# A change to a kernel

A Trainium2 kernel in Tile. Each change is traced through the code before it is run; then its result is given, and at the end why.

## The inputs

From the reference program:

~~~python
D_MODEL = 1024
BATCH = 1
SEQ = 512
DEPTH = 1
F32 = jnp.float32
CHUNK = 64
N_BRANCH = 4
BRANCH_WIDTH = D_MODEL
EPS = 1e-6
SSM_HEAD_DIM = 64
SSM_HEADS = BRANCH_WIDTH // SSM_HEAD_DIM
SSM_GROUPS = 4
SSM_STATE = 128
SSM_CONV = 4
SSM_XBC = BRANCH_WIDTH + 2 * SSM_GROUPS * SSM_STATE
LRU_BLOCKS = 16
LRU_BLOCK = BRANCH_WIDTH // LRU_BLOCKS
LRU_CONV = 4
LRU_C = 8.0
RET_HEADS = 8
RET_QK_DIM = 64
RET_V_DIM = BRANCH_WIDTH // RET_HEADS
RET_QK = RET_HEADS * RET_QK_DIM
ROPE_BASE = 10000.0
RWKV_HEAD = 64
RWKV_HEADS = BRANCH_WIDTH // RWKV_HEAD
RWKV_W_LORA = 64
RWKV_A_LORA = 64
RWKV_G_LORA = 128
RWKV_IN = 3 * BRANCH_WIDTH + RWKV_W_LORA + RWKV_A_LORA + RWKV_G_LORA
RWKV_LN_EPS = 64e-5
D_FF = 256 * ((8 * D_MODEL // 3 + 255) // 256)
FFN_CONV = 3
IN_SPLITS = (BRANCH_WIDTH, SSM_XBC, SSM_HEADS,
             BRANCH_WIDTH, BRANCH_WIDTH,
             RET_QK, RET_QK, BRANCH_WIDTH, BRANCH_WIDTH,
             RWKV_IN,
             N_BRANCH * D_MODEL)
def setup_inputs(seed=0):
    out = dict(first_inputs(seed))
    for name, value in second_inputs(seed + 1).items():
        if name != "x":
            out[name + "_2"] = value
    return out
def setup_inputs(seed=0):
    import zlib
    import numpy as np
    out = dict(_drawn_inputs(seed))
    spreads = {}
    factors = {'mix_norm_2': 8.0,
     'w_in_2': 5.684,
     'a_cmp_pos_k_2': 8.0,
     'a_cmp_w1_k_2': 8.0,
     'a_cmp_w2_k_2': 8.0,
     'a_cmp_pos_v_2': 8.0,
     'a_cmp_w1_v_2': 8.0,
     'a_cmp_w2_v_2': 8.0,
     'b_sinks_2': 64.0,
     'c_q_norm_2': 8.0,
     'c_w_q_up_2': 8.0,
     'c_kv_norm_2': 8.0,
     'c_w_kv_up_2': 8.0,
     'w_branch_gate_2': 8.0,
     'w_branch_a_2': 7.421,
     'w_branch_b_2': 8.0,
     'w_branch_c_2': 8.0,
     'w_out_2': 5.061,
     'ffn_norm_2': 52.82,
     'ple_norm_2': 64.0,
     'w_ple_gate_2': 39.464,
     'p_2': 8.0,
     'w_ple_proj_2': 8.0}
    for name, (base, spread) in spreads.items():
        noise = np.random.default_rng([zlib.crc32(name.encode()), seed]).standard_normal(out[name].shape)
        drawn = base * np.exp(spread * noise) if base else spread * noise
        out[name] = __import__('jax').numpy.asarray(drawn.astype(out[name].dtype))
    for name, factor in factors.items():
        out[name] = (out[name] * factor).astype(out[name].dtype)
    return out
~~~

## The kernel

This version passes the check below. Parts that the changes do not touch are left out, as marked.

~~~python
# ... lines 1 to 3 stand in the diff
import concourse.tile as tile
from concourse import mybir
from concourse.masks import make_identity
from concourse._compat import with_exitstack
F32 = mybir.dt.float32
F32R = mybir.dt.float32r
I32 = mybir.dt.int32
AF = mybir.ActivationFunctionType
ALU = mybir.AluOpType
AX = mybir.AxisListType
PSUM = bass.MemoryType.PSUM
DRAM = bass.MemoryType.DRAM
P = 128
S = 512
D = 1024
KC = D // P
EPS = 1e-6
# ... lines 21 to 27 stand in the diff
def _param_layout():
    sizes = [
        ("norm_mix", 8), ("ssm_conv_w", 64), ("ssm_conv_b", 16), ("ssm_norm", 8), ("ssm_d", 8),
        ("lru_conv_w", 32), ("lru_conv_b", 8), ("lru_b_a", 8), ("lru_b_i", 8), ("lru_lam", 8),
        ("ret_norm", 8), ("rwkv_mu", 26), ("rwkv_w0", 8), ("rwkv_a0", 8), ("rwkv_k_k", 8),
        ("rwkv_k_a", 8), ("rwkv_r_k", 8), ("rwkv_ln_w", 8), ("rwkv_ln_b", 8), ("norm_ffn", 8),
        ("ffn_conv_w", 132), ("ffn_conv_b", 44), ("norm_final", 8),
        ("mix_norm_2", 16), ("ffn_norm_2", 16), ("ple_norm_2", 16), ("c_q_norm_2", 4),
        ("c_kv_norm_2", 4), ("final_norm_2", 8),
    ]
    out, c = {}, 0
    for n, w in sizes:
        out[n] = (c, w)
        c += w
    return out, c
PAR, NPAR = _param_layout()
CON = {}
_c = 0
for _n, _w in (("bdones", 128), ("maskb", 128), ("maskk", 128), ("causal", 128), ("scanm", 512),
               ("cos", 512), ("sin", 512)):
    CON[_n] = (_c, _w)
    _c += _w
NCON = _c
CON2 = {}
_c = 0
for _n, _w in (("cneg", 128), ("bneg", 256), ("cm01", 128), ("cmneg", 128), ("freq", 4)):
    CON2[_n] = (_c, _w)
    _c += _w
NCON2 = _c
class Unit:
    def __init__(self, b, pool, T, n, sc, keys, mask, mw, v, out, gate=None, sink=None, add=False, done=None):
        self.__dict__.update(locals())
    def scores(self):
        b, n = self.b, self.n
        pt = b.psum()
        for lo, hi, prods in self.keys:
            for i, (q, k) in enumerate(prods):
                b.mm(pt[:, lo * n:hi * n], q, k, start=i == 0, stop=i == len(prods) - 1)
        self.s = pt[:, :self.T * n].rearrange("p (t n) -> p t n", t=self.T)
    def softmax(self):
        b, n, T, s, nc = self.b, self.n, self.T, self.s, self.b.nc
        d = s[:, :, n - self.mw:]
        b.add(d, d, b.con2[self.mask][:, None].to_broadcast([P, T, self.mw]))
        mx, sm = b.t2("a2", T), b.t2("a2", T)
        nc.vector.tensor_reduce(mx, s, axis=AX.X, op=ALU.max)
        if self.sink is None:
            b.ts(mx, mx, -self.sc)
        else:
            b.ts(mx, mx, self.sc)
            b.tt(mx, mx, self.sink, ALU.max)
            es = b.t2("a2", T)
            b.sub(es, self.sink, mx)
            b.ts(mx, mx, -1.0)
            b.act(es, es, AF.Exp)
        self.P = b.pt_(self.pool, "P")
        for t in range(T):
            b.act(self.P[:, t * n:(t + 1) * n], s[:, t], AF.Exp, bias=mx[:, t:t + 1], scale=self.sc,
                  accum=sm[:, t:t + 1])
        if self.sink is not None:
            b.add(sm, sm, es)
        nc.vector.reciprocal(sm, sm)
        if self.gate is not None:
            b.mul(sm, sm, self.gate)
        self.coef = sm
    def transposes(self):
        b, w = self.b, self.T * self.n
        pt = b.psum()
        for k in range(w // P):
            b.nc.tensor.transpose(pt[:, k * P:(k + 1) * P], self.P[:, k * P:(k + 1) * P], b.ident)
        self.PT = b.pt_(self.pool, "PT")
        b.act(self.PT[:, :w], pt[:, :w], AF.Copy)
    def values(self):
        b, T = self.b, self.T
        po = b.plt()
        nb = self.n // P
        for t in range(T):
            for k in range(nb):
                b.mm(po[:, 64 * t:64 * t + 64], self.PT[:, (t * nb + k) * P:(t * nb + k + 1) * P], self.v[t][k],
                     start=k == 0, stop=k == nb - 1)
        if self.add:
# ... lines 108 to 114 left out
class B:
    def __init__(self, ctx, tc, ap):
# ... lines 117 to 119 left out
        self.wr = e(tc.tile_pool(name="wr", bufs=NWR))
        self.wh = e(tc.tile_pool(name="wh", bufs=3))
        self.tiny = e(tc.tile_pool(name="tiny", bufs=4))
        self.hp = e(tc.tile_pool(name="hp", bufs=1))
        self.pj = e(tc.tile_pool(name="pj", bufs=2, space=PSUM))
        self.ps = e(tc.tile_pool(name="ps", bufs=4, space=PSUM))
        self.pl = e(tc.tile_pool(name="pl", bufs=2, space=PSUM))
        self.dr = e(tc.tile_pool(name="dr", bufs=1, space=DRAM))
        self.n = 0
    def name(self, s):
        self.n += 1
        return f"{s}{self.n}"
# ... lines 132 to 137 left out
    def mm(self, out, lhsT, rhs, start=True, stop=True):
# ... lines 139 to 159 left out
        return self.pj.tile([P, S], F32, tag="pj", name=self.name("pj"))
# ... lines 161 to 170 left out
        raw = self.wr.tile([P, 1024], F32, tag="wr", name=self.name("wr"))
        self.dma(raw[:, :n], src)
        hi = self.wh.tile([P, 1024], F32R, tag="whi", name=self.name("whi"))
        lo = self.wh.tile([P, 1024], F32R, tag="wlo", name=self.name("wlo"), bufs=2)
# ... lines 175 to 177 left out
        (wh, wl), (xh, xl) = ws, xs
        self.mm(out, wh, xh, start=first, stop=False)
        self.mm(out, wh, xl, start=False, stop=False)
        self.mm(out, wl, xh, start=False, stop=last)
# ... lines 182 to 188 left out
    def proj(self, src, x, kc=KC, m=P):
        return self.pmm(self.wtile(src, kc * m), 0, x, kc, m)
# ... lines 191 to 259 left out
    def new_h(self):
        self.h = tuple([self.hp.tile([P, S], F32R, tag=t, name=self.name(t), bufs=KC) for _ in range(KC)]
                       for t in ("hhi", "hlo"))
    def first_norm(self):
        self.new_h()
        with self.tc.tile_pool(name="n1", bufs=1) as pool:
            xt = pool.tile([P, KC, S], F32, name="xt0")
            acc = pool.tile([P, S], F32, name="xacc")
            row = pool.tile([P, S], F32, name="xrow")
            for c in range(KC):
                self.dma(xt[:, c], self.ap["xT"][c])
            for c in range(KC):
# ... lines 272 to 278 left out
            for c in range(KC):
# ... lines 280 to 283 left out
    def rwkv_setup(self, pool):
# ... lines 285 to 302 left out
        for i in range(2):
# ... lines 304 to 309 left out
            self.bd.append(t)
# ... lines 311 to 315 left out
    def rwkv_lora(self, pool):
        t = self.mix(pool, self.proj(self.w1(0), self.h), 24, "mr", 2)
        self.act(self.twl[:64], t[:64], AF.Tanh)
        self.act(self.tal[64:], t[64:], AF.Copy)
        t = self.mix(pool, self.proj(self.w1(1), self.h), 25, "mr", 2)
        self.act(self.sg, t, AF.Tanh, scale=0.5)
        self.ts(self.sg, self.sg, 0.5, 0.5, ALU.mult, ALU.add)
    def rwkv_proj(self, pool, p):
        out = []
        for i, tag in enumerate(("mr", "mk", "mv")):
            ps = self.proj(self.w1(2 + 3 * p + i), self.h)
            out.append(self.mix(pool, ps, 8 * i + p, tag, 2))
# ... lines 328 to 451 left out
    def rwkv_scan_setup(self, pool):
        self.zb = []
        for i in range(2):
# ... lines 455 to 458 left out
            self.zb.append(t)
# ... lines 460 to 510 left out
    def rwkv_out(self, pool, p, o, y):
# ... lines 512 to 534 left out
        pg = self.psum()
        self.mm(pg, self.g2[:, p * P:(p + 1) * P], self.sg)
        self.mul(t, t, pg)
        self.dma(y[p], t)
    def conv4(self, pool, ps, w, n, ch, b, tag, bufs=2, taps=4):
# ... lines 540 to 545 left out
    def lru(self, pool, c, y):
        nc = self.nc
        e = lambda tag, bufs=1: pool.tile([P, S], F32, tag=tag, name=self.name(tag), bufs=bufs)
        ps = self.proj(self.w1(26 + 2 * c + 1), self.h)
# ... lines 550 to 573 left out
        pg = self.proj(self.w1(26 + 2 * c), self.h)
        g = e("lg")
        self.act(g, pg, AF.Square, scale=math.sqrt(0.044715))
        self.stt(g, g, 1.0, pg, ALU.add, ALU.mult)
        self.act(g, g, AF.Tanh, scale=GC)
        self.stt(g, g, 1.0, pg, ALU.add, ALU.mult)
# ... lines 580 to 583 left out
    def silu_gate(self, pool, ps, tag, tmp, bufs=1):
# ... lines 585 to 590 left out
    def ssm_setup(self, pool, tmp):
        nc, dr = self.nc, self.dr
        pt = self.proj(self.ap["w_dt"], self.h, m=16)
# ... lines 594 to 657 left out
    def ssm_conv(self, pool, i, ch, tag, bufs):
        ps = self.proj(self.w1(i), self.h)
# ... lines 660 to 665 left out
    def ssm_group(self, pool, g, y):
# ... lines 667 to 685 left out
        xs.append(self.ssm_conv(pool, base + 3, 2 * g + 1, "sx", 2))
# ... lines 687 to 708 left out
        for j in range(2):
# ... lines 710 to 731 left out
            z = self.silu_gate(pool, self.proj(self.w1(base + 4 + j), self.h), "sz", ("stmp", 2))
# ... lines 733 to 741 left out
    def rope(self, pool, ps, cos, sin, half, rows, tag, bufs=1, tmp=(("ropr", 1), ("rops", 1))):
# ... lines 743 to 755 left out
    def stack(self, pool, src, e, tag, bufs=1):
# ... lines 757 to 761 left out
    def dup(self, pool, src, e, tag, bufs=1):
# ... lines 763 to 770 left out
    def ret_pair(self, pool, j, y):
# ... lines 772 to 774 left out
        q = self.rope(pool, self.proj(self.w1(base), self.h), self.con["cos"], self.con["sin"], 32, P, "rq")
        yield
        k = self.rope(pool, self.proj(self.w1(base + 1), self.h), self.con["cos"], self.con["sin"], 32, P, "rk")
# ... lines 778 to 781 left out
        for b in range(4):
            o = pv[b // 2][:, (b % 2) * 256:(b % 2) * 256 + 256]
            for kc in range(KC):
                wh, wl = wv[kc // 4]
                ws = slice((kc % 4) * 256, (kc % 4 + 1) * 256)
                self.mm3(o, (self.h[0][kc][:, blk(b)], self.h[1][kc][:, blk(b)]), (wh[:, ws], wl[:, ws]),
                         kc == 0, kc == KC - 1)
# ... lines 789 to 792 left out
        for e in range(2):
# ... lines 794 to 829 left out
            g = self.silu_gate(pool, self.proj(self.w1(base + 2 + e), self.h), "rg", ("rops", 1))
# ... lines 831 to 833 left out
    def new_y(self, pool):
        return tuple([pool.tile([P, S], F32R, tag=t, name=self.name(t), bufs=KC) for _ in range(KC)]
                     for t in ("yh", "yl"))
    def branch(self, pool, m, y, norm=None):
        yh, yl = self.new_y(pool)
        for c in range(KC):
# ... lines 840 to 846 left out
        for j in range(KC):
            pg = self.proj(self.ap["w_gate"][m * KC + j], self.h)
            th = pool.tile([P, S], F32, tag="gth", name=self.name("gth"), bufs=2)
            self.act(th, pg, AF.Tanh, scale=0.5)
            pb = self.proj(self.ap["w_branch"][m * KC + j], (yh, yl))
# ... lines 852 to 869 left out
    def spill(self):
        return self.dr.tile([KC, P, S], F32, name=self.name("xs"))
    def out_proj(self, pool, w, m, xres, gain, g0, tag="xr", bufs=4):
# ... lines 873 to 875 left out
        for j in range(KC):
            po = self.proj(w[j], m)
# ... lines 878 to 884 left out
    def ffn(self, up, down, conv, pool, done):
        groups = ((0, 8), (8, 16), (16, 22))
        t2 = lambda tag, bufs=2: pool.tile([P, S], F32, tag=tag, name=self.name(tag), bufs=bufs)
        xa = [pool.tile([P, S], F32, tag="xa", name=self.name("xa"), bufs=KC) for _ in range(KC)]
        fw, fb = PAR["ffn_conv_w"][0], PAR["ffn_conv_b"][0]
        def ups(q):
            lo, hi = groups[q]
            g = tuple([pool.tile([P, S], F32R, tag=t, name=self.name(t), bufs=16) for _ in range(lo, hi)]
                      for t in ("gh", "gl"))
            for c in range(lo, hi):
                pv = self.proj(up[2 * c], self.h)
# ... lines 896 to 899 left out
                pg = self.proj(up[2 * c + 1], self.h)
                z = t2("fg")
                self.mul(z, pg, self.row)
# ... lines 903 to 913 left out
        def downs(q, g):
            lo, hi = groups[q]
            for j in range(KC):
                pt = self.proj(down[j][:, lo * P:hi * P], g, kc=hi - lo)
# ... lines 918 to 928 left out
    def mid_norm(self, pool, xa, acc):
# ... lines 930 to 934 left out
        for c in range(KC):
# ... lines 936 to 939 left out
    def block1(self, dbg=None):
        tc = self.tc
        ys = [self.dr.tile([KC, P, S], F32, name=f"y{m}") for m in range(4)]
        self.first_norm()
        def drain(g):
            for _ in g:
                pass
        def chain(gs):
            for g in gs:
                yield from g
        def weave(main, fill, ratio):
            n, live = 0.0, True
            for _ in main:
                n += 1.0 / ratio
                while live and n >= 1.0:
                    live = next(fill, self) is not self
                    n -= 1.0
            return fill
        with tc.tile_pool(name="r1", bufs=1) as pool, tc.tile_pool(name="lr", bufs=1) as lp:
# ... lines 959 to 961 left out
            for p in range(8):
# ... lines 963 to 965 left out
                drain(self.rwkv_core(pool, p, *cur))
                drain(self.lru(lp, p, ys[1]))
        with tc.tile_pool(name="sm", bufs=1) as sp, ExitStack() as st:
# ... lines 969 to 971 left out
            rp = st.enter_context(tc.tile_pool(name="rt", bufs=1))
            fill = chain([f for g in range(4) for f in (self.ssm_group(sp, g, ys[0]), self.ret_pair(rp, g, ys[2]))])
            inv = self.rwkv_inverse(ip)
            drain(weave(inv, fill, 1.2))
            drain(fill)
            ssrow = self.cp1.tile([P, S], F32, name="ssrow")
            self.rstd_rows(self.ssacc, ssrow)
        with tc.tile_pool(name="bp", bufs=1) as bp:
            self.xp = bp
            self.merged = [self.xp.tile([P, S], F32, tag="x", name=self.name("mg"), bufs=KC) for _ in range(KC)]
            with tc.tile_pool(name="r2", bufs=1) as pool:
                self.rwkv_scan_setup(pool)
                fill = chain([self.branch(bp, 0, ys[0], ("ssm_norm", ssrow)), self.branch(bp, 1, ys[1]),
                              self.branch(bp, 2, ys[2])])
                def scans():
                    for pp in range(4):
# ... lines 988 to 990 left out
                        os = [pool.tile([P, 8, 64], F32, tag="o", name=self.name("o"), bufs=2) for _ in prs]
# ... lines 992 to 1003 left out
                drain(weave(scans(), fill, 1.0))
                drain(fill)
            drain(self.branch(bp, 3, ys[3]))
            mh, ml = self.new_y(bp)
            for c in range(KC):
                self.split(mh[c], ml[c], self.merged[c], scale=0.5)
            self.out_proj(bp, self.ap["w_out"], (mh, ml), self.ap["xT"], "norm_ffn", 0)
        with tc.tile_pool(name="ff", bufs=1) as pool:
            acc = pool.tile([P, S], F32, name="acc1")
            xa = []
            def done(j, x):
                self.norm_in(pool, j, x, None, acc)
                xa.append(x)
# ... lines 1017 to 1037 left out
    def rope_tables(self, tmp):
# ... lines 1039 to 1047 left out
        for _ in range(3):
            q = 2.0 ** (math.floor(math.log2(rest)) - 9)
            parts.append(math.floor(rest / q) * q)
            rest -= parts[-1]
        parts.append(rest)
# ... lines 1053 to 1076 left out
    def rope_load(self, pool, n, row):
        out = []
        for d in self.rope_t[n]:
# ... lines 1080 to 1083 left out
            out.append(t)
# ... lines 1085 to 1128 left out
            w = self.wr.tile([P, 1024], F32, tag="wr", name=self.name("wr"))
# ... lines 1130 to 1145 left out
    def attn_a_setup(self, pool, i):
# ... lines 1147 to 1149 left out
        pj = lambda c: self.proj(wi(c), self.h)
# ... lines 1151 to 1179 left out
        for g in range(2):
            kd.append([pool.tile([P, 2, S], F32R, tag="kd", name=self.name("kd"), bufs=4) for _ in range(2)])
# ... lines 1182 to 1188 left out
        for t in range(2):
            a["v"].append(self.to_tokens(pool, self.row_evac(pool, pj(4 + t)), "vN", bufs=4))
            yield
        ms = self.row_evac(pool, self.proj(self.ap["w_misc"][i], self.h, m=64), "ms", 1, rows=64)
# ... lines 1193 to 1199 left out
        for c in range(4):
            a["q"].append(self.rope2(pool, pj(6 + c), self.csr, 32, "qr", 4))
# ... lines 1202 to 1209 left out
    def units(self, seq):
        seq = iter(seq)
        q = []
        while True:
            u = next(seq, None)
# ... lines 1215 to 1219 left out
            q.append(u)
# ... lines 1221 to 1223 left out
            if len(q) > 3:
                w = q.pop(0)
# ... lines 1226 to 1230 left out
    def new_on(self, pool):
        return [pool.tile([P, S], F32, tag="oN", name=self.name("oN"), bufs=4) for _ in range(4)]
    def o_chunk(self, oN, o, c):
        pt = self.psum()
        for j in range(4):
            self.nc.tensor.transpose(pt[:, j * P:(j + 1) * P], oN[j][:, c * P:(c + 1) * P], self.ident)
        self.split(o[0][c], o[1][c], pt)
    def attn_a(self, pool, o):
# ... lines 1239 to 1241 left out
        oN = self.new_on(pool)
        for j in range(4):
# ... lines 1244 to 1267 left out
            self.act(oN[j], po, AF.Copy)
            yield
        def seq():
            for c in range(4):
                for e in range(2):
                    h, g = 2 * c + e, c // 2
                    q = self.stack(pool, a["q"][c], e, "qs", 2)
                    for j in range(4):
                        n = P * (j + 1)
                        for ts in (((0, 1),) if j < 2 else ((0,), (1,))):
# ... lines 1278 to 1280 left out
                            yield Unit(self, pool, len(ts), n, sc, [(0, len(ts), keys)], "cneg", P,
                                       [[a["v"][t][:, b, 64 * g:64 * g + 64] for b in range(j + 1)] for t in ts],
                                       oN[j][:, 64 * h:64 * h + 64], gate=a["g"][:, j, 3 * h + 1 + ts[0]:3 * h + 2 + ts[-1]],
                                       add=True, done=(lambda c=c: self.o_chunk(oN, o, c)) if last else None)
        yield from self.units(seq())
    def attn_b_setup(self, pool, i):
        w = self.ap["w_in2"]
        pj = lambda c: self.proj(w[i * 20 + c], self.h)
        b = {}
        k = self.rope2(pool, pj(10), self.csr, 32)
        b["kd"] = [[pool.tile([P, S], F32R, tag="bk", name=self.name("bk"), bufs=4) for _ in range(2)]
                   for g in range(2)]
        for g in range(2):
            self.dup_into(*b["kd"][g], k, g)
        yield
        b["v"] = self.to_tokens(pool, self.row_evac(pool, pj(11)), "vN", bufs=4)
        yield
        b["q"] = []
        for c in range(4):
            b["q"].append(self.dr.tile([P, S], F32, name=self.name("dq")))
            self.dma(b["q"][c], self.rope2(pool, pj(12 + c), self.csr, 32))
            yield
        self.Bb = b
    def attn_b(self, pool, i, o):
# ... lines 1305 to 1307 left out
        oN = self.new_on(pool)
        def seq():
            for c in range(4):
# ... lines 1311 to 1314 left out
                for j in range(4):
# ... lines 1316 to 1319 left out
                    yield Unit(self, pool, 2, n, sc, keys, "bneg" if j else "cneg", n, [v, v],
                               oN[j][:, c * P:(c + 1) * P],
                               sink=self.sink[:, 8 * i + 2 * c:8 * i + 2 * c + 2],
                               done=(lambda c=c: self.o_chunk(oN, o, c)) if j == 3 else None)
        yield from self.units(seq())
    def attn_c_setup(self, pool, i):
        w = self.ap["w_in2"]
        pj = lambda c: self.proj(w[i * 20 + c], self.h)
        c_ = {}
        kp, sw = self.A["kpe"], pool.tile([P, S], F32, tag="rb", name=self.name("rb"), bufs=2)
        for a in range(2):
            self.dma(sw[32 + 16 * a:48 + 16 * a], kp[48 - 16 * a:64 - 16 * a])
        cos, sin = self.csr32 = self.rope_load(pool, "32", None)
        r = slice(32, 64)
        self.mul(kp[r], kp[r], cos[r])
        self.mul(sw[r], sw[r], sin[r])
        self.add(kp[r], kp[r], sw[r])
        c_["kpe"] = kp
        for n, c0, gn in (("q", 16, "c_q_norm_2"), ("k", 18, "c_kv_norm_2")):
            xs, sq = [], []
            for u in range(2):
                x = self.row_evac(pool, pj(c0 + u))
                sq.append(pool.tile([P, S], F32, tag="rb", name=self.name("rb"), bufs=2))
                self.act(sq[u], x, AF.Square)
                xs.append(x)
                yield
            row = self.w2(pool)
            self.rstd_rows(sq, row, 256)
            hi, lo = [], []
            for u in range(2):
                self.stt(xs[u], xs[u], self.par(gn, 2 * i + u), row)
                hi.append(pool.tile([P, S], F32R, tag="c%sh" % n, name=self.name("ch"), bufs=2))
                lo.append(pool.tile([P, S], F32R, tag="c%sl" % n, name=self.name("cl"), bufs=2))
                self.split(hi[u], lo[u], xs[u])
            c_[n] = (hi, lo)
            yield
        c_["pe"] = []
        for c in range(2):
            c_["pe"].append(self.dr.tile([P, S], F32, name=self.name("dpe")))
            self.dma(c_["pe"][c], self.rope2(pool, self.proj(self.ap["w_qup"][6 * i + 3 * c + 2], c_["q"], 2),
                                             self.csr32, 16))
            yield
        self.C = c_
    def attn_c(self, pool, i, o):
        nc, a = self.nc, self.C
        sc = 96 ** -0.5
        blk = lambda b: slice(b * P, (b + 1) * P)
        wv = self.wtile(self.ap["w_kvv"][i])
        vN = [pool.tile([P, S], F32, tag="vN", name=self.name("cvN"), bufs=4) for _ in range(4)]
        for b in range(4):
            pt = self.psum()
            for u in range(2):
                s = slice(u * S, (u + 1) * S)
                self.mm3(pt, (a["k"][0][u][:, blk(b)], a["k"][1][u][:, blk(b)]), (wv[0][:, s], wv[1][:, s]),
                         u == 0, u == 1)
            self.act(vN[b], pt, AF.Copy)
        kf = []
        for e in range(2):
            t = [pool.tile([P, S], F32R, tag="bk", name=self.name("kf"), bufs=4) for _ in range(2)]
            self.act(t[0][64:96], a["kpe"][32:64], AF.Copy)
            self.tt(t[1][64:96], a["kpe"][32:64], t[0][64:96].bitcast(F32), ALU.subtract)
            kf.append(t)
        yield
        oN = self.new_on(pool)
        def seq():
            for c in range(4):
                if c % 2 == 0:
                    pe = pool.tile([P, S], F32, tag="qs", name=self.name("pe"), bufs=2)
                    self.dma(pe, a["pe"][c // 2])
                qn = self.proj(self.ap["w_qup"][6 * i + 3 * (c // 2) + c % 2], a["q"], 2)
                kn = self.proj(self.ap["w_kvk"][4 * i + c], a["k"], 2)
                for e in range(2):
                    h = 2 * c + e
                    q = slice(64 * e, 64 * e + 64)
                    r = slice(32 * (h % 4), 32 * (h % 4) + 32)
                    qf = [pool.tile([P, S], F32R, tag="qr", name=self.name("qf"), bufs=4) for _ in range(2)]
                    self.act(qf[0][:64], qn[q], AF.Copy)
                    self.tt(qf[1][:64], qn[q], qf[0][:64].bitcast(F32), ALU.subtract)
                    self.act(qf[0][64:96], pe[r], AF.Copy)
                    self.tt(qf[1][64:96], pe[r], qf[0][64:96].bitcast(F32), ALU.subtract)
                    k = kf[e]
                    self.act(k[0][:64], kn[q], AF.Copy)
                    self.tt(k[1][:64], kn[q], k[0][:64].bitcast(F32), ALU.subtract)
                    for j in range(4):
                        n = P * (j + 1)
                        keys = [(qf[x][:96, blk(j)], k[y][:96, :n]) for x, y in ((0, 0), (0, 1), (1, 0))]
                        yield Unit(self, pool, 1, n, sc, [(0, 1, keys)], "cneg", P,
                                   [[vN[b][:, 64 * h:64 * h + 64] for b in range(j + 1)]],
                                   oN[j][:, 64 * h:64 * h + 64],
                                   done=(lambda c=c: self.o_chunk(oN, o, c)) if e == 1 and j == 3 else None)
        yield from self.units(seq())
# ... lines 1411 to 1433 stand in the diff
        with tc.tile_pool(name="cp2", bufs=1) as self.cp2:
            self.block2_consts()
            for i in range(2):
                self.layer2(i, i == 1)
    def weave(self, main, fill, ratio):
        n, live = 0.0, True
        for _ in main:
            n += 1.0 / ratio
            while live and n >= 1.0:
                live = next(fill, self) is not self
                n -= 1.0
    def layer2(self, i, last):
        tc = self.tc
        drain, chain = _drain, _chain
# ... lines 1448 to 1470 stand in the diff
        with tc.tile_pool(name="ff2", bufs=1) as pool:
            acc = pool.tile([P, S], F32, name=self.name("acc2_"))
            xa = []
            def done(j, x):
                if j == 0:
                    self.new_h()
                self.norm_in(pool, j, x, self.par("ple_norm_2", 8 * i + j), acc)
                xa.append(x)
            self.ffn(self.ap["ffn_up2"][44 * i:44 * i + 44], self.ap["ffn_down2"][8 * i:8 * i + 8], False, pool, done)
            self.new_row(acc)
            pt = pool.tile([P, 2, S], F32, name=self.name("pT"))
            self.dma(pt, self.ap["pT"][i])
            ph = [pool.tile([P, S], F32R, tag="gh", name=self.name("ph"), bufs=16) for _ in range(2)]
            pl = [pool.tile([P, S], F32R, tag="gl", name=self.name("pl"), bufs=16) for _ in range(2)]
            for u in range(2):
                self.split(ph[u], pl[u], pt[:, u])
            acc3 = pool.tile([P, S], F32, name=self.name("acc3_"))
            h = self.h
            if not last:
                self.x = self.spill()
                self.new_h()
            for j in range(KC):
                pg = self.proj(self.ap["w_pg"][KC * i + j], h)
                t = pool.tile([P, S], F32, tag="fg", name=self.name("fg"), bufs=2)
                self.mul(t, pg, self.row)
                self.act(t, t, AF.Tanh, scale=0.5)
                pp = self.proj(self.ap["w_pp"][KC * i + j], (ph, pl), 2)
                self.stt(t, t, 1.0, pp, ALU.add, ALU.mult)
                self.stt(xa[j], t, 0.5, xa[j], ALU.mult, ALU.add)
                if last:
                    self.norm_in(pool, j, xa[j], None, acc3)
                else:
                    self.dma(self.x[j], xa[j])
                    self.norm_in(pool, j, xa[j], self.par("mix_norm_2", 8 * (i + 1) + j), acc3)
            if not last:
                self.new_row(acc3)
            else:
                row = pool.tile([P, S], F32, name="frow")
                self.rstd_rows(acc3, row)
                for j in range(KC):
                    self.stt(xa[j], xa[j], self.par("final_norm_2", j), row)
                    self.dma(self.ap["out"][j], xa[j])
def _drain(g):
    for _ in g:
        pass
def _chain(gs):
    for g in gs:
        yield from g
@with_exitstack
def tile_two_blocks(ctx: ExitStack, tc: tile.TileContext, ap):
    b = B(ctx, tc, ap)
    b.consts()
    with tc.tile_pool(name="rp0", bufs=1) as tmp:
        b.rope_tables(tmp)
    with tc.tile_pool(name="cp1", bufs=1) as b.cp1:
        b.block1_consts()
        b.block1()
    b.block2()
def _np_consts(np):
    f = np.float32
    con = np.zeros((P, NCON), f)
    def put(name, a):
        c, w = CON[name]
        con[:, c:c + w] = a
    i = np.arange(P)
    put("bdones", (i[:, None] // 64 == i[None, :] // 64))
    s, t = i[:, None] % 64, np.arange(64)[None, :]
    put("maskb", np.concatenate([s < t, -1.0 * (s <= t)], 1))
    put("maskk", np.concatenate([s < t, 1.0 * (s <= t)], 1))
    put("causal", i[:, None] <= i[None, :])
    put("scanm", np.broadcast_to((np.arange(S) % 64 != 0), (P, S)))
    inv = f(10000.0) ** (-np.arange(0, 64, 2, dtype=f) / f(64))
    ang = np.arange(S, dtype=f)[:, None] * inv[None, :]
    put("cos", np.cos(ang).T[i % 32])
    put("sin", np.sin(ang).T[i % 32] * np.where(i % 64 < 32, -1.0, 1.0)[:, None])
    lg = np.log1p(-np.exp2(-5.0 - np.arange(8.0)))
    sp, lf = np.arange(P)[:, None], np.arange(S)[None, :]
    dec = np.exp(lg[:, None, None] * np.abs(lf - sp)) * (lf // 64 >= sp // 64) * 64 ** -0.5
    c2 = np.zeros((P, NCON2), f)
    def put2(name, a):
# ... lines 1551 to 1572 left out
def _arrays(np, i):
# ... lines 1574 to 1583 left out
    a["xT"] = np.ascontiguousarray(np.asarray(i["x"])[0].T).reshape(KC, P, S)
# ... lines 1585 to 1634 left out
    for l in range(2):
        k2, v2 = (v["a_cmp_w2_" + t][l].reshape(2, P, 64) for t in "kv")
        w2.append(np.concatenate([k2[0], k2[0], k2[1], k2[1], v2[0], v2[1]], 1))
    a["cmp_w2"] = np.stack(w2)
    qu = []
    for l in range(2):
        for q in range(2):
# ... lines 1642 to 1644 left out
            qu.append(_pack(np, v["c_w_q_up"][l], np.concatenate([nope, pe])))
# ... lines 1646 to 1649 left out
    a["w_bg"] = cat(lambda l: _pack(np, v["w_branch_gate"][l]))
# ... lines 1651 to 1660 left out
def kernel(**inputs):
    import numpy as np
    import concourse.bacc as bacc
    from concourse.bass_utils import run_bass_kernel_spmd
# ... lines 1665 to 1668 left out
    ap["out"] = nc.dram_tensor("out", (KC, P, S), F32, kind="ExternalOutput").ap()
# ... lines 1670 to 1674 left out
~~~

## The check

Each version is built for the chip and then run in the instruction-level simulator with its race detector on. The run must end, and the outputs must be finite and agree with the reference within bounds. A version can fail by a data race, a semaphore race, a deadlock, NaN or inf, wrong values, a read of memory that it has not written, or a refusal by the build. The simulator fills memory that was never written with NaN and refuses most reads of bytes that still belong to an earlier tile. Tile gives a tile its slot at its first write; tiles of one tag take their slots in the order in which the code first writes them, while other ready work may be reordered; a deadlock over slots is found when the kernel is built.

## Change 1, to the kernel above

~~~diff
--- before.py
+++ after.py
@@ -1,3 +1,4 @@
+import itertools
 import math
 from contextlib import ExitStack
 import concourse.bass as bass
@@ -21,7 +22,8 @@
 FF1 = 2816
 NFF = FF1 // P
 NW2 = 3
-NWR = 2
+NWR = 3
+NG = 6
 NP = {"P": 3, "PT": 2}
 CDEC = 0.5 * math.exp(-0.5)
 GC = math.sqrt(2.0 / math.pi)
@@ -1411,23 +1413,25 @@
     def new_o(self, pool):
         return tuple([pool.tile([P, S], F32R, tag="o", name=self.name("o"), bufs=8) for _ in range(4)]
                      for _ in range(2))
-    def gates2(self, pool, i, m, gs):
-        for j in range(KC):
-            pg = self.proj(self.ap["w_bg"][i * 24 + m * 8 + j], self.h)
-            t = pool.tile([P, S], F32, tag="gt", name=self.name("gt"), bufs=KC)
+    def gates2(self, pool, i):
+        for j in range(3 * KC):
+            pg = self.proj(self.ap["w_bg"][i * 24 + j], self.h)
+            t = pool.tile([P, S], F32, tag="gt", name=self.name("gt"), bufs=NG)
             self.mul(t, pg, self.row)
             self.act(t, t, AF.Tanh, scale=0.5)
-            gs.append(t)
+            self.gs.append(t)
             yield
-    def branch2(self, pool, i, m, o, gs):
+    def branch2(self, pool, i, m, o, gates):
         for j in range(KC):
-            t = gs[j]
+            t = self.gs.pop(0)
             pb = self.proj(self.ap["w_br2"][(i * 3 + m) * KC + j], o, 4)
             if m == 0:
                 self.stt(self.merged[j], t, 1.0, pb, ALU.add, ALU.mult)
             else:
                 self.stt(t, t, 1.0, pb, ALU.add, ALU.mult)
                 self.add(self.merged[j], self.merged[j], t)
+            yield
+            next(gates, None)
             yield
     def block2(self):
         tc = self.tc
@@ -1448,23 +1452,25 @@
         with tc.tile_pool(name="at", bufs=1) as pool:
             drain(self.attn_a_setup(pool, i))
             oa = self.new_o(pool)
-            gs = [[], [], []]
-            fill = chain([self.attn_b_setup(pool, i), self.attn_c_setup(pool, i), self.gates2(pool, i, 0, gs[0])])
+            self.gs = []
+            gates = self.gates2(pool, i)
+            fill = chain([self.attn_b_setup(pool, i), self.attn_c_setup(pool, i), itertools.islice(gates, NG)])
             self.weave(self.attn_a(pool, oa), fill, 2.0)
             drain(fill)
             mg = [pool.tile([P, 2, S], F32, tag="kd", name=self.name("mg"), bufs=4) for _ in range(4)]
             self.merged = [mg[j // 2][:, j % 2] for j in range(KC)]
             ob = self.new_o(pool)
-            fill = chain([self.branch2(pool, i, 0, oa, gs[0]), self.gates2(pool, i, 1, gs[1])])
+            fill = self.branch2(pool, i, 0, oa, gates)
             self.weave(self.attn_b(pool, i, ob), fill, 1.0)
             drain(fill)
             oc = self.new_o(pool)
-            fill = chain([self.branch2(pool, i, 1, ob, gs[1]), self.gates2(pool, i, 2, gs[2])])
+            fill = self.branch2(pool, i, 1, ob, gates)
             self.weave(self.attn_c(pool, i, oc), fill, 2.2)
             drain(fill)
-            drain(self.branch2(pool, i, 2, oc, gs[2]))
+            drain(self.branch2(pool, i, 2, oc, gates))
             mm = ([pool.tile([P, S], F32R, tag="o", name=self.name("mm"), bufs=8) for _ in range(KC)],
-                  [pool.tile([P, S], F32R, tag="gt", name=self.name("mm"), bufs=KC) for _ in range(KC)])
+                  [pool.tile([P, S], F32R, tag="gt" if c < NG else "oN", name=self.name("mm"),
+                             bufs=NG if c < NG else 4) for c in range(KC)])
             for c in range(KC):
                 self.split(mm[0][c], mm[1][c], self.merged[c], scale=0.5)
             self.out_proj(pool, self.ap["w_out2"][8 * i:8 * i + 8], mm, self.x, "ffn_norm_2", 8 * i, "vN", 4)
~~~

### Trace

1. The diff in order.
 - `import itertools`: a name for host-side Python only.
 - `NWR = 3`, `NG = 6`: pool `wr` goes from 2 to 3 slots of [P, 1024] F32, 4096 bytes more per partition while `wr` is open. `NG` is new.
 - `gates2`: one generator of 24 gates, tag `gt` with 6 slots instead of 8, appended to `self.gs`.
 - `branch2`: pops from `self.gs`, then yields, advances `gates`, yields.
 - `layer2`: one `gates` generator, `islice(gates, NG)` in the first fill, plain `branch2` fills after it.
 - `mm[1]`: six tiles on `gt`, two on `oN` (4 slots).

2. Weights and order of gates. The old index was `i * 24 + m * 8 + j` and the new one is `i * 24 + j` with j to 23, so gate 8m+j reads the same block. `self.gs.pop(0)` is first in, first out. The first pop gives gate 0, the ninth (m=1, j=0) gives gate 8, the last (m=2, j=7) gives gate 23. Pairing is the same.

3. Does `itertools.islice(gates, NG)` swallow a seventh gate? It calls next six times and stops without a seventh call. Gate 5 is appended before its yield, so `len(self.gs)` is 6 after `drain(fill)`. The islice is exhausted then, so no second consumer competes. `_chain` does `yield from` on any iterable, so the islice is acceptable.

4. Can `pop(0)` meet an empty list? After p pops, min(24, 6+p) gates have been made.
 - p=1: gate 6 is made after gate 0 is used.
 - p=8 (end of m=0): 14 made.
 - p=16 (end of m=1): 22 made.
 - p=18 (m=2, j=1): gate 23 is made.
 - p=24: 24 made; later `next(gates, None)` returns None.

 The list holds 6 before each pop until the tail and never runs dry. Each `branch2` is drained before the next, so the nested `next` is complete too.

5. Slots of `gt`. Gate 6 is the seventh tile and needs gate 0's slot. Gate 0's last reader for m=0 is `self.stt(self.merged[j], t, 1.0, pb, ...)`, which precedes `next(gates, None)` in the code. For m=1, j=0, gate 8 is last read by `self.add(self.merged[j], self.merged[j], t)`, and gate 14 takes that slot after it. No first write in `gt` waits on a later popped gate, so this closes.

6. Late gates still read `self.h` and `self.row`. The last gate is made at m=2, j=1, while new h tiles and row come no earlier than `out_proj`, which is called after `drain(self.branch2(pool, i, 2, oc, gates))`. Nothing printed in `attn_b` or `attn_c` rewrites them: `attn_c_setup` puts its row in `self.w2(pool)`. The gates see the same operands.

7. Tag `o`: 8 slots, and `oa` fills all 8. `ob` is first written by `o_chunk` inside `attn_b`, while `branch2` m=0 still reads `oa` up to j=7. That fill now yields twice per j, so j=7 is the 15th fill step instead of the 8th. Does a blocked `ob` write stop j=7? The printed body of j=7 needs `pj`, weight slots, `oa`, a gate and `merged`. The printed units of `attn_b` use `ps` and `pl` and do not call `proj`. Ready work may overtake the blocked split, so j=7 goes ahead and frees `oa`. No cycle here.

8. `attn_c` is tighter, since it calls `proj` itself. Ratio 2.2 places fill step 15 near main step 33. With 8 units per c, and `if len(q) > 3` giving a lag of about three units, `o_chunk` for c=0, 1, 2 comes near steps 12, 20, 28 (lines of `units` left out, so approximate). All three splits wait for `ob`, which `branch2` m=1 j=7 reads. Each holds a `ps` bank after its transposes, so three of four banks can be held.

9. Does j=7 depend on attention through `pj` (2 slots)? `qn` and `kn` of c=3 come before it in `pj` order. They are released once `qf` and `k` of e=0 and e=1 are written. Tag `qr` has 4 slots, two per e, so `qf` for c=3, e=1 needs the scores of c=2, e=1, units up to 23. `k[0][:64]` for e=1 is overwritten after the same scores. Only o_chunks 0 and 1 precede those scores in `ps` order (unit 23's own chunk comes after its values), leaving at least two banks. So `qn` and `kn` of c=3 are released and j=7 runs.

10. Would one free bank be enough if the lag differs by a few units? A score bank is freed by `softmax`, which needs a `P` slot freed by the transposes of three units back; these come earlier in `ps` order. A transpose bank is freed by the copy to `PT`, which needs values two units back; those use `pl`, drained into `oN`. Neither of these releases needs a later `ps` tile, so one bank suffices. The fourth `o_chunk` comes after all scores. This suspicion closes by the slot chain.

11. Other readers of `pj`: a gate's product holds its bank until `self.mul(t, pg, self.row)`, whose slot waits on an earlier branch `stt` (step 5). That `stt` needs its own `pb`, earlier in `pj` order. The chain points backwards.

12. `mm[1]`: c=0..5 take `gt` slots of gates 18..23, whose last reads are m=2, j=2..7, all before the splits. c=6, 7 take `oN` slots of the `attn_c` tiles, last read by the transposes of `o_chunk` c=3, which feed `oc` and hence `branch2` m=2. `mm[0]` takes the `o` slots after `oc`. `oN` tiles are [P, S] F32 and the new ones [P, S] F32R, 2048 bytes each; `bufs=4` matches `new_on`. The split is the same instruction into SBUF with the same dtype. `out_proj` uses `vN` for its residual, not `oN`.

13. `merged` is unaffected: m=0 writes each of 8 halves of the four `kd` tiles, m=1 and m=2 add. All of m=0 is drained before m=1.

14. Space. In `at`, `gt` gives back 2 × 2048 = 4096 bytes and `wr` takes 4096, net zero. In the other phases `wr` adds 4 KiB net. The Trainium skill gives about 208 KiB usable per partition. In `ff2`, printed tiles come to gh 32, gl 32, xa 16, h 32, weights 12+12+8, fg 4, acc, acc3, frow and pT 10: about 158 KiB before constants and left-out tiles. The totals of `r1`+`lr`, `sm`+`rt` and `bp`+`r2` cannot be formed, because their lines are left out. That the offset is exact only in `at` leaves a modest risk elsewhere.

15. `wr` with 3 slots: a third raw weight can be loaded ahead. The readers of a `wtile` weight are the splits into `whi`/`wlo`; slot reuse is tracked per tile. No fixed index into `wr` is printed.

16. Weighing. The queue arithmetic, gate pairing, slot reuse and tile sizes close. The riskiest new access is the split into `oc` waiting for j=7 of `branch2` m=1, closed by `qr` having four slots and the scores preceding the third chunk. What stays open is 4 KiB in the block-1 phases, then a slot cycle in left-out lines. The forecast is a pass.

Verdict before the run: it passes the check (chance of passing: 82 in 100).

### Result

The version passed the check.

## Why change 1 passed

A near version deadlocked:

~~~text
DeadlockException: Deadlock detected!
Tile gt3232_15960 (needed by I-15961, InstTensorTensor from kernel.py::142) is waiting for a slot of tag 'gt' of pool 'at' (bufs=6); all of that tag's slots are held by gt3115_15451, gt3135_15539, gt3154_15621, gt3174_15709, gt3193_15790, gt3212_15872.
Tile whi3375_16468 (needed by I-16470, InstActivation from kernel.py::135) is waiting for a slot of tag 'whi' of pool 'wh' (bufs=3); all of that tag's slots are held by whi3343_16332, whi3352_16372, whi3363_16417.
[cut]
~~~

From that version to this one (the hunks that bear on the fault; one other is left out):

~~~diff
--- before.py
+++ after.py
@@ -1413,15 +1414,15 @@
         return tuple([pool.tile([P, S], F32R, tag="o", name=self.name("o"), bufs=8) for _ in range(4)]
                      for _ in range(2))
-    def gates2(self, pool, i, m, gs):
-        for j in range(KC):
-            pg = self.proj(self.ap["w_bg"][i * 24 + m * 8 + j], self.h)
+    def gates2(self, pool, i):
+        for j in range(3 * KC):
+            pg = self.proj(self.ap["w_bg"][i * 24 + j], self.h)
             t = pool.tile([P, S], F32, tag="gt", name=self.name("gt"), bufs=NG)
             self.mul(t, pg, self.row)
             self.act(t, t, AF.Tanh, scale=0.5)
-            gs.append(t)
+            self.gs.append(t)
             yield
-    def branch2(self, pool, i, m, o, gs):
+    def branch2(self, pool, i, m, o, gates):
         for j in range(KC):
-            t = gs[j]
+            t = self.gs.pop(0)
             pb = self.proj(self.ap["w_br2"][(i * 3 + m) * KC + j], o, 4)
             if m == 0:
@@ -1430,4 +1431,6 @@
                 self.stt(t, t, 1.0, pb, ALU.add, ALU.mult)
                 self.add(self.merged[j], self.merged[j], t)
+            yield
+            next(gates, None)
             yield
     def block2(self):
@@ -1450,6 +1453,7 @@
             drain(self.attn_a_setup(pool, i))
             oa = self.new_o(pool)
-            gs = [[], [], []]
-            fill = chain([self.attn_b_setup(pool, i), self.attn_c_setup(pool, i), self.gates2(pool, i, 0, gs[0])])
+            self.gs = []
+            gates = self.gates2(pool, i)
+            fill = chain([self.attn_b_setup(pool, i), self.attn_c_setup(pool, i), itertools.islice(gates, NG)])
             self.weave(self.attn_a(pool, oa), fill, 2.0)
             drain(fill)
@@ -1457,12 +1461,12 @@
             self.merged = [mg[j // 2][:, j % 2] for j in range(KC)]
             ob = self.new_o(pool)
-            fill = chain([self.branch2(pool, i, 0, oa, gs[0]), self.gates2(pool, i, 1, gs[1])])
+            fill = self.branch2(pool, i, 0, oa, gates)
             self.weave(self.attn_b(pool, i, ob), fill, 1.0)
             drain(fill)
             oc = self.new_o(pool)
-            fill = chain([self.branch2(pool, i, 1, ob, gs[1]), self.gates2(pool, i, 2, gs[2])])
+            fill = self.branch2(pool, i, 1, ob, gates)
             self.weave(self.attn_c(pool, i, oc), fill, 2.2)
             drain(fill)
-            drain(self.branch2(pool, i, 2, oc, gs[2]))
+            drain(self.branch2(pool, i, 2, oc, gates))
             mm = ([pool.tile([P, S], F32R, tag="o", name=self.name("mm"), bufs=8) for _ in range(KC)],
                   [pool.tile([P, S], F32R, tag="gt" if c < NG else "oN", name=self.name("mm"),
~~~

The place most easily broken is the seventh gate. Tag `gt` has `bufs=NG`, six slots, and a slot is freed only by a read in `branch2`. The new code asks for exactly six gates first, with `itertools.islice(gates, NG)`. Each later gate comes from `next(gates, None)`, after the `stt` or `add` that last reads the popped gate. So gate 6 takes gate 0's slot after its reader in code order, and the same lag of six holds up to gate 23.

The near version kept six slots, but its `gates2` made eight gates for m=0, all drained before `branch2` began. The message fits: `gt3232_15960` waits while six `gt` tiles hold every slot. Its first writer is a tensor-tensor instruction, likely gate 6's `self.mul(t, pg, self.row)`.

Reordering did not help, likely because `pj` has two banks. The products of gates 6 and 7 would hold both, and the first `pb`, whose `stt` would free gate 0, comes third on that tag. The `whi` line, with its three slots held, fits projections backed up behind that; the message as cut names no `pj` tile.

The rule comes from the stated slot behaviour and the message: first writes follow code order within a tag, so a slot's last reader must not need a later tile of a tag that is blocked by the wait for that slot.

The trace in hindsight. The forecast was right. Steps 3, 4 and 5 decided it: six gates up front, then one after each use; their counts recompute correctly. Step 11 added the `pj` chain, but its "whose slot waits on an earlier branch `stt`" is incomplete for gates 14 to 23. Those take the slots of gates 8 to 17, last read by `self.add`; gates 0 to 5 wait for no earlier gate. The backward direction still holds.

Steps 7 to 10 and 15 rested partly on left-out lines of `units`, `attn_b`, `psum` and the second `wr` use. The pass settles, for build and simulator, the 4 KiB in the phases of step 14 and the slot-cycle doubt of step 16. A chip was not run.

To carry over. When a tag is cut below the number of tiles a producer makes before its consumer starts, count the tiles requested before the first release, and check that the releasing instruction needs no later tile of a shared tag such as `pj`.
